# Adaptive-norm encoder: feed-forward layers, pooling branch and bidirectional chunked delta-rule scan

A Trainium2 kernel in Tile, and a series of changes to it. Each change is traced through the code, then its result is given.

The kernel is written as Python generators that `run_until` interleaves by estimated time; flags, the `held` set and the slots of tagged tiles order them, and Tile supplies the semaphores. Dense products run on TensorE as float32r high and low parts, accumulated in PSUM. The scan works per pair of group and feature block, in macros of eight 64-token chunks per direction: `scan_prep` builds decayed operands, `scan_inv` inverts the triangular blocks, and `scan_state` carries the state. The state of two heads sits as two diagonal 64x64 blocks in `SBD`, which is zeroed once. Each direction has its own PSUM bank, and the short-lived side products share two slots of tag "sM".

## The inputs

The reference program's inputs, by name, type and shape:

~~~text
x_prompt: float32 [1, 512, 1024]
x_sample: float32 [1, 1024, 1024]
c_prompt: float32 [1, 1024]
c_sample: float32 [1, 1024]
ada_w: float32 [1, 1024, 9216]
ada_b: float32 [1, 9216]
n1_pre: float32 [1, 1024]
n1_post: float32 [1, 1024]
f1_w1: float32 [1, 1024, 2816]
f1_w3: float32 [1, 1024, 2816]
f1_w2: float32 [1, 2816, 1024]
nm_pre: float32 [1, 1024]
nm_post: float32 [1, 1024]
w_in: float32 [1, 1024, 2464]
shift_mu: float32 [1, 1952]
pool_w: float32 [1, 4, 128, 128]
pool_scale: float32 [1, 512]
w0: float32 [1, 2, 512]
w2: float32 [1, 2, 64, 512]
a0: float32 [1, 2, 512]
a2: float32 [1, 2, 64, 512]
g2: float32 [1, 160, 512]
k_k: float32 [1, 512]
k_a: float32 [1, 512]
r_k: float32 [1, 512]
lnx_g: float32 [1, 512]
lnx_b: float32 [1, 512]
w_out: float32 [1, 1024, 1024]
n2_pre: float32 [1, 1024]
n2_post: float32 [1, 1024]
f2_w1: float32 [1, 1024, 2816]
f2_w3: float32 [1, 1024, 2816]
f2_w2: float32 [1, 2816, 1024]
~~~

## The kernel

This version passes the check below. Parts that the changes do not touch are left out, as marked.

~~~python
import math
from contextlib import ExitStack
import concourse.bass as bass
import concourse.tile as tile
from concourse import mybir
from concourse.masks import make_identity
from concourse._compat import with_exitstack
F32 = mybir.dt.float32
F32R = mybir.dt.float32r
I32 = mybir.dt.int32
AF = mybir.ActivationFunctionType
ALU = mybir.AluOpType
PSUM = bass.MemoryType.PSUM
DRAM = bass.MemoryType.DRAM
P = 128
D = 1024
KT = D // P
DFF = 2816
NF = DFF // P
TB = 512
L = 64
NC = TB // L
DECAY_C = math.exp(-0.5)
RMS_EPS = 1e-6
GN_EPS = 64e-5
L2_EPS = 1e-12
WINDOWS = (2, 4, 8, 16)
PAD = 8
AFTER_STATE = 200
AFTER_OTHER = 400
CHAIN_LEAD = 300
PRIO_INV, PRIO_PREP, PRIO_POST, PRIO_NORM, PRIO_ZFIN = -0.5, -0.5, 0.8, 0, 0.9
POOL_LATE = 4000
OUT_AT = 7
PIPE_LEAD = -300
GO, WAIT, CHAIN, PIPE = -1.0, -2.0, -3.0, -4.0
class Estimate:
    EXP = "Exp"
    def __init__(self):
        self.free = dict.fromkeys("VSGTY", 0.0)
        self.seen, self.rings, self.whole = {}, {}, set()
        self.last, self.table, self.moved = 0.0, None, 0.0
    def ring(self, t, key, bufs, whole=False):
        r = self.rings.setdefault(key, [])
        name = t.tensor.name
        if len(r) >= bufs:
            old = self.seen.pop(r.pop(0), [])
            self.seen[name] = [(0, 999, 0, 1 << 40) + e[4:] for e in old[-8:]]
        r.append(name)
        if whole:
            self.whole.add(name)
        return t
    def slot(self, key, bufs, n=1):
        r = self.rings.get(key, [])
        old = r[:max(0, len(r) + n - bufs)]
        return max([max(q[4], q[5]) + q[7] for t in old for q in self.seen.get(t, ())], default=0.0)
    def ready(self, ap):
        return max([q[4] + q[7] for q in self.seen.get(ap.tensor.name, ())], default=0.0)
    def box(self, ap):
        name = ap.tensor.name
        if name in self.whole:
            return name, 0, 999, 0, 1 << 40
        a = ap.ap
        ps = abs(a[0][0]) if len(a) > 1 else 1 << 40
        p0, f0 = divmod(ap.offset, ps)
        f1 = f0
        for st, n in list(a)[1:]:
# ... lines 68 to 72 left out
    def op(self, e, name, args, kw):
# ... lines 74 to 80 left out
        for (nm_, p0, p1, f0, f1), w in boxes:
            for q in self.seen.get(nm_, ()):
                if q[0] < p1 and p0 < q[1] and q[2] < f1 and f0 < q[3]:
                    t = max(q[4], q[5] if w else 0.0)
                    t0 = max(t0, t + (0.0 if e == "T" else 130.0) if e == q[6] else t + q[7])
        lat = 150.0
        if name == "dma_start":
            cost, t = 60.0, max(t0 + 1700.0, self.moved)
            self.moved = t + n * out.shape[0] / 90.0
            lat = self.moved + 1400.0 - t0 - cost
        elif e == "S":
            f = str(args[2]) if len(args) > 2 else ""
            cost = 85 + 0.833 * n + (190 if hasattr(kw.get("scale"), "tensor") else 0)
            t = "e" if "Exp" in f else "s" if ("Silu" in f or "Tanh" in f) else self.table
            if t != self.table:
                cost += 1280
                self.table = t
        elif e == "V":
            cost = 65 + 1.04 * n + (60 if name == "scalar_tensor_tensor" else 0)
        elif e == "G":
            cost = {"memset": 50 + n, "tensor_scalar": 217 + 1.05 * n, "tensor_copy": 200 + 3 * n}.get(name, 100 + 2.2 * n)
        else:
            l = args[1]
            k, m = l.shape[0], 1
            for q in l.shape[1:]:
                m *= q
            if name == "transpose":
                cost = 125.0
            elif "32r" in str(l.dtype):
                cost = n / 2.35
            elif m <= 4:
                cost = 0.57 * n
            elif n >= 128:
                cost = 2.1 * n
            elif n >= 64:
                cost = 125.0 if k <= 64 else 190.0 if m > 64 else 78.0
            else:
                cost = 130.0 if m > 64 else 55.0
            lat = 200.0
        self.t0_ = t0
        t1 = t0 + cost
        self.free[e] = t1
        if name == "dma_start":
            e = "D"
        else:
            self.last = max(self.last, t1 + lat)
        for (nm_, p0, p1, f0, f1), w in boxes:
            l = self.seen.setdefault(nm_, [])
            if w:
                l[:] = [q for q in l if not (p0 <= q[0] and q[1] <= p1 and f0 <= q[2] and q[3] <= f1)]
                l.append((p0, p1, f0, f1, t1, 0.0, e, lat))
            else:
                l.append((p0, p1, f0, f1, 0.0, t1, e, lat))
            if len(l) > 48:
                del l[:16]
class Queue:
    def __init__(self, est, key, eng):
        self.est, self.key, self.eng = est, key, eng
    def __getattr__(self, name):
        f = getattr(self.eng, name)
        def call(*args, **kw):
            self.est.op(self.key, name, args, kw)
            return f(*args, **kw)
        return call
def rev(ap):
    a = [list(x) for x in ap.ap]
    st, n = a[-1]
    a[-1] = [-st, n]
    return bass.AP(tensor=ap.tensor, offset=ap.offset + st * (n - 1), ap=a)
@with_exitstack
def encoder_kernel(ctx, tc, x_prompt, x_sample, c_prompt, c_sample, ada_w, ada_b, n1_pre, n1_post,
# ... lines 152 to 154 left out
    nc = tc.nc
    est = Estimate()
    V, S, G, T, SY = (Queue(est, *q) for q in (("V", nc.vector), ("S", nc.scalar), ("G", nc.gpsimd), ("T", nc.tensor),
                                               ("Y", nc.sync)))
    ctx.enter_context(tc.manual_schedule())
    uid = [0]
    def nm(s):
        uid[0] += 1
        return f"{s}{uid[0]}"
    cp = ctx.enter_context(tc.tile_pool(name="const", bufs=1))
    mp = ctx.enter_context(tc.tile_pool(name="main", bufs=1))
    pm = ctx.enter_context(tc.tile_pool(name="pmain", bufs=1, space=PSUM))
    ps = ctx.enter_context(tc.tile_pool(name="pside", bufs=1, space=PSUM))
    dp = ctx.enter_context(tc.tile_pool(name="scratch", bufs=1, space=DRAM))
    def ct(shape, dt=F32, name="c"):
        n = nm(name)
        return cp.tile(shape, dt, name=n, tag=n)
    def dt_(shape, name="d"):
        n = nm(name)
        return dp.tile(shape, F32, name=n, tag=n)
    def mt(shape, tag, bufs, dt=F32, pool=None):
        return est.ring((pool or mp).tile(shape, dt, name=nm(tag), tag=tag, bufs=bufs), (id(pool), tag), bufs)
    def pt(shape, tag, bufs, pool=None):
        return est.ring((pool or pm).tile(shape, F32, name=nm(tag), tag=tag, bufs=bufs), (id(pool), tag), bufs, True)
    class Proc:
        def __init__(self, gen, prio):
            self.gen, self.prio, self.ready, self.cond = gen, prio, est.free["T"], None
    procs = []
    def spawn(gen, prio):
        procs.append(Proc(gen, prio))
    def run_until(stop):
        while not stop():
            clock = est.free["T"]
            for p_ in procs:
                if p_.cond is not None and p_.cond():
                    p_.cond = None
                    p_.ready = max(p_.ready, clock)
            live = [p_ for p_ in procs if p_.cond is None]
            assert live
            now = [p_ for p_ in live if p_.ready <= clock]
            if now:
                p_ = min(now, key=lambda q: q.prio)
            else:
                p_ = min(live, key=lambda q: q.ready)
                est.free["T"] = p_.ready
            est.last = 0.0
            try:
                r = next(p_.gen)
            except StopIteration:
                procs.remove(p_)
                continue
            if callable(r):
                p_.cond = r
            elif isinstance(r, tuple):
                p_.ready = r[0]
            elif r == GO:
                p_.ready = 0.0
            elif r == PIPE:
                p_.ready = est.last - PIPE_LEAD
            elif r == CHAIN:
                p_.ready = est.last - CHAIN_LEAD
            else:
                p_.ready = max(est.last + (AFTER_STATE if p_.prio == 0 else AFTER_OTHER), est.free["T"] + (0.0 if r == WAIT else r))
    flags = set()
    def until(f):
        while f() > est.free["T"] + 100:
            yield (f(),)
    def banks(n=1):
        yield from until(lambda: est.slot((id(ps), "sM"), 2, n))
    def pick():
        now = est.free["T"]
        return V if max(now, est.free["V"]) + 600 <= max(now, est.free["G"]) + 1200 else G
    def there(*tiles):
        yield from until(lambda: max(est.ready(t) for t in tiles))
    def free(tag, bufs, *reads):
        yield from until(lambda: max([est.slot((id(None), tag), bufs)] + [est.ready(x) for x in reads]))
    def has(*k):
        return lambda: all(x in flags for x in k)
    def mm(out, lhsT, rhs, start=True, stop=True):
        T.matmul(out, lhsT, rhs, start=start, stop=stop, skip_group_check=True)
    def tr(out, in_, ident_):
        T.transpose(out, in_, ident_)
# ... lines 237 to 273 left out
    G.memset(edge, 1.0)
    for gi, w in enumerate(WINDOWS):
        for i in range(w // 2):
            G.memset(edge[:, gi, 0, i:i + 1], float(w) / float(w // 2 + i))
# ... lines 278 to 281 left out
    def rows_in(dst, r0, ap, n, q=SY):
        q.dma_start(dst[r0:r0 + n, :], ap.rearrange("(r q) -> r q", q=P))
    rows_in(rowsC, 0, c_prompt[0], 8, S)
    rows_in(rowsC, 8, c_sample[0], 8, S)
    pc_ = pt([P, TB], "y", 2)
    tr(pc_[:, 0:16], rowsC[0:16, :], ident[0:16, 0:16])
    S.activation(sc.rearrange("p k b -> p b k"), pc_[:, 0:16].rearrange("p (b k) -> p b k", b=2), AF.Silu)
# ... lines 289 to 301 left out
    def vector_loads():
# ... lines 303 to 308 left out
        todo += [(rowsA, 72 + 8 * i, v[0], 8) for i, v in
                 enumerate((n1_pre, n1_post, nm_pre, nm_post, n2_pre, n2_post))]
        todo += [(rowsB, 0, shift_mu[0, 0:15 * P], 15), None, (rowsB, 16, pool_scale[0], 4)]
        todo += [(rowsB, 20 + 8 * i, v[0].rearrange("d q -> (d q)"), 8) for i, v in enumerate((w0, a0))]
        todo += [(rowsB, 36 + 4 * i, v[0], 4) for i, v in enumerate((k_k, k_a, r_k, lnx_g, lnx_b))]
        for i, x in enumerate(todo):
            if x is None:
                SY.dma_start(rowsB[15:16, 0:32], shift_mu[0:1, 15 * P:15 * P + 32])
# ... lines 317 to 321 left out
    def vector_loads2():
        SY.dma_start(w2s, w2[0].rearrange("d r f -> (d r) f"))
        SY.dma_start(a2s, a2[0].rearrange("d r f -> (d r) f"))
        SY.dma_start(g2mu1[96:128, 0:1], shift_mu[0, 15 * P:15 * P + 32].rearrange("(p o) -> p o", o=1))
        V.tensor_scalar(g2muh[96:128], g2mu1[96:128], 0.5, None, op0=ALU.mult)
        V.tensor_scalar(g2mu1[96:128], g2mu1[96:128], -1.0, 1.0, op0=ALU.mult, op1=ALU.add)
# ... lines 328 to 367 left out
        def load(i):
            if i < len(items):
                g, kt = items[i]
                n = 2048 if g < 4 else 1024
                t = mt([P, 2048], "ada", 3, pool=pool)
                SY.dma_start(t[:, 0:n], ada_w[0, kt * P:(kt + 1) * P, g * 2048:g * 2048 + n])
                tiles[i] = t
# ... lines 375 to 414 left out
    class WStream:
        def __init__(self, items):
            self.items, self.raw, self.out = items, {}, {}
            self.i, self.nl, self.ns = 0, 0, 0
        def load(self, upto):
            while self.nl <= min(upto, len(self.items) - 1):
                t = mt([P, TB], "wraw", 5)
                vw, src = self.items[self.nl]
                SY.dma_start(t.rearrange("p (k f) -> p k f", k=vw), src)
                self.raw[self.nl] = t
                self.nl += 1
        def split(self, upto):
            while self.ns <= min(upto, len(self.items) - 1):
# ... lines 428 to 434 left out
                E = G if g_ < now + POOL_LATE or g_ < v_ else V
# ... lines 436 to 438 left out
        def get(self):
            i = self.i
            self.i += 1
            self.split(i + 3)
            self.load(i + 8)
            return self.out.pop(i)
    def cols(w, c0):
        v = w[0, :, c0:c0 + P].rearrange("(k p) f -> p k f", p=P)
        return [(4, v[:, 0:4, :]), (4, v[:, 4:8, :])]
# ... lines 448 to 465 left out
    NAHEAD = 5
    def z_order(ahead, tail):
        one = lambda cs: [("z", c, [i]) for i in range(2) for c in cs]
        n = len(zcols)
        o = one(range(ahead)) + [("z", c, [0, 1]) for c in range(ahead, n - tail)] + one(range(n - tail, n))
        o.insert(max(2 * ahead, 4), ("g",))
        return o
    def z_items(order):
        return [i for x in order if x[0] == "z" for i in cols(w_in, zcols[x[1]][2])]
# ... lines 475 to 479 left out
    held = set()
    def take(k):
        while k in held:
            yield lambda: k not in held
        held.add(k)
    def give(k):
        held.remove(k)
    def take_acc():
        free = lambda: [k for k in range(2 if tailp else 1) if ("acc", k) not in held]
        while not free():
            yield lambda: bool(free())
        k = free()[0]
        held.add(("acc", k))
        return k
    def rsqrt(x, n, tag="ry", bufs=2):
        t = mt([P, 16], "rt", 2)
        y = mt([P, 16], tag, bufs)
        V.tensor_scalar(t[:, 0:n].bitcast(I32), x.bitcast(I32), 1, None, op0=ALU.logical_shift_right)
        V.tensor_scalar(y[:, 0:n].bitcast(I32), t[:, 0:n].bitcast(I32), -1, 0x5F3759DF, op0=ALU.mult, op1=ALU.add)
        for _ in range(3):
            V.scalar_tensor_tensor(t[:, 0:n], y[:, 0:n], -0.5, x, ALU.mult, ALU.mult)
            V.tensor_tensor(t[:, 0:n], t[:, 0:n], y[:, 0:n], ALU.mult)
            V.scalar_tensor_tensor(y[:, 0:n], t[:, 0:n], 1.5, y[:, 0:n], ALU.add, ALU.mult)
        return y[:, 0:n]
    class Sumsq:
        def __init__(self, k=0):
            self.acc = self.pend = None
            self.k, self.pool = k, tailp[0] if k else mp
        def add(self, ap, eng=None):
            self.flush(eng)
            if self.acc is None:
                self.acc = mt([P, TB], "acc%d" % self.k, 1, pool=self.pool)
                S.activation(self.acc, ap, AF.Square)
            else:
                self.pend = mt([P, TB], "ss%d" % self.k, 1 + self.k, pool=self.pool)
                S.activation(self.pend, ap, AF.Square)
        def flush(self, eng=None):
            if self.pend is not None:
                (eng or pick()).tensor_tensor(self.acc, self.acc, self.pend, ALU.add)
                self.pend = None
        def finish(self):
            self.flush()
            pr = pt([P, TB], "y", 2)
            for j in range(4):
                mm(pr[:, j:j + 1], self.acc[:, j * P:(j + 1) * P], ones_col)
            ms = mt([P, 16], "ms", 2)
            V.tensor_scalar(ms[:, 0:4], pr[:, 0:4], 1.0 / D, RMS_EPS, op0=ALU.mult, op1=ALU.add)
            self.r = rsqrt(ms[:, 0:4], 4, "rstat", 6)
    def bcast(r):
        pb = pt([P, TB], "y", 2)
        for j in range(4):
            tr(pb[:, j * P:(j + 1) * P], r[:, j:j + 1].to_broadcast([P, P]), ident)
        rb = mt([P, TB], "rb", 1)
        S.activation(rb, pb, AF.Copy)
        return rb
    NB = 3
    GROUP = (1, 1, 0)
    xs = [dt_([KT, P, TB], "xs") for _ in range(NB)]
    XIN = (x_sample[0, 0:TB, :], x_sample[0, TB:2 * TB, :], x_prompt[0])
    YOUT = (y_sample[0, 0:TB, :], y_sample[0, TB:2 * TB, :], y_prompt[0])
# ... lines 540 to 543 left out
    def xload(src, kt):
        t = mt([P, TB], "xk", 3)
        S.dma_start(t, src[kt])
        return t
    def xget_of(src, k0=0, k1=KT):
        nxt = {kt: xload(src, kt) for kt in range(k0, k0 + 2)}
        def get(kt):
            if kt + 2 < k1:
                nxt[kt + 2] = xload(src, kt + 2)
            return nxt.pop(kt)
        return get
    def h_half(key, i, pool=None):
        hh, hl = (mt([P, 4, TB], f"{t}{i}", 1, F32R, pool) for t in ("hh", "hl"))
        hbuf.setdefault(key, []).extend((hh[:, kt, :], hl[:, kt, :]) for kt in range(4))
# ... lines 558 to 564 left out
        def scaled(kt):
            x = xget(kt)
            yield from there(x)
            t = mt([P, TB], "sq", 2)
            V.tensor_tensor(t, x, rb, ALU.mult)
            return t
# ... lines 571 to 593 left out
        def load(tt):
            xt = mt([P, D], "xst", 4, pool=pool)
            SY.dma_start(xt, XIN[b][tt * P:(tt + 1) * P, :])
            return xt
# ... lines 598 to 631 left out
    def mm3(out, w, h, sl, first, last):
        (wh, wl), (hh, hl) = w, h
        mm(out, wh[:, sl], hh, start=first, stop=False)
        yield GO
        mm(out, wh[:, sl], hl, start=False, stop=False)
        yield GO
        mm(out, wl[:, sl], hh, start=False, stop=last)
        yield GO
# ... lines 640 to 655 left out
    def take_y(pool):
        yield from take(("y", pool))
        pl, tag = pool if isinstance(pool, tuple) else (pool, "y")
        return mt([P, KT, TB], tag, 1, pool=pl)
    def post_gen(b, stage, y, sq, ci, ypool, last=False):
        g = GROUP[b]
        yield from take("norm")
# ... lines 663 to 748 left out
    def ffn_gen(b, which, key, on_h_free=None, ypool=None, insert=None):
# ... lines 750 to 791 left out
        def yacc(c):
            for d in range(KT):
                yield from ycol(c, d)
        def among(c):
            at = [(2 + d // 4, d % 4 * 2 + 1) for d in range(KT)] if c == 0 else \
                [(d // 2, 7 if d % 2 else 3 if d else 5) for d in range(KT)]
            def step(i, kt):
                if (i, kt) in at:
                    yield from ycol(c, at.index((i, kt)))
            return step
        NCH = NF // 2
# ... lines 803 to 818 left out
    GT = (TB, 2 * TB)
# ... lines 820 to 824 left out
    def z_tags(zp):
        if zp is None:
            return {"zraw": ("gh", 4), "zout": ("gl", 4), "zsum": ("gl", 4), "zsq": ("acc0", 1)}
        return {"zraw": ("zraw", NAHEAD), "zout": ("zout", 3), "zsum": ("zsum", 2), "zsq": ("zsq", 1)}
    def z_finish(g, blocks, kind, j, zt, zw_, so_, gt):
        TT = GT[g]
        NTT = TT // P
        Z = zs[g]
# ... lines 833 to 858 left out
        if kind == "gw":
            for jj in range(4):
                for i, b in enumerate(blocks):
# ... lines 862 to 864 left out
                    mm(pg, gt["w"][:, 0, sl], gt["g"][:, ts], stop=False)
                    mm(pg, gt["w"][96:128, 1, sl], gt["g2"][96:128, ts], start=False)
                    o = so_()
                    S.activation(o, pg, AF.Copy)
# ... lines 869 to 873 left out
        out = zo[:, 0:TT]
        pr = slice(96, 128) if kind == "g2" else slice(0, P)
        mcol1, mcolh = (g2mu1[96:128, 0:1], g2muh[96:128, 0:1]) if kind == "g2" else \
            (mu1[:, mi:mi + 1], muh[:, mi:mi + 1])
# ... lines 878 to 891 left out
        if kind == "v":
            vr = zw_("zsum")[:, 0:TT]
            S.activation(vr, rev(out), AF.Copy)
            for d, src in enumerate((out, vr)):
                for q in range(len(blocks)):
                    pz = pt([P, TB], "y", 2)
                    for tt in range(4):
                        tr(pz[:, tt * P:(tt + 1) * P], src[:, q * TB + tt * P:q * TB + (tt + 1) * P], ident)
# ... lines 900 to 905 left out
        if kind == "k":
# ... lines 907 to 910 left out
            yield WAIT
            pr_ = pt([P, TB], "y", 2)
            for tt in range(NTT):
                mm(pr_[:, 2 * tt:2 * tt + 2], sq[:, tt * P:(tt + 1) * P], bones2)
            ss = mt([P, 16], "ms", 2)
            V.tensor_scalar(ss[:, 0:2 * NTT], pr_[:, 0:2 * NTT], L2_EPS * L2_EPS, None, op0=ALU.max)
            r_ = rsqrt(ss[:, 0:2 * NTT], 2 * NTT)
            rbc = sq[:, 0:TT]
            V.tensor_copy(rbc.rearrange("p (t h f) -> p t h f", h=2, f=64),
                          r_.rearrange("p (t h) -> p t h", h=2).unsqueeze(3).to_broadcast([P, NTT, 2, 64]))
            yield WAIT
            for i, b in enumerate(blocks):
                pb = pt([P, TB], "y", 2)
                for t4 in range(4):
                    tt = i * 4 + t4
# ... lines 926 to 929 left out
    def zfin_gen(g, live):
        while True:
# ... lines 932 to 934 left out
            if f is None:
                zq.pop(0)
                held.discard("zfin")
                give(("y", None))
                flags.add(("z", g))
                return
# ... lines 941 to 944 left out
    def z_gen(g, order, blocks, keys, zp, on_h_free=None):
        TT = GT[g]
# ... lines 947 to 951 left out
        nraw = tags["zraw"][1]
        last = max(i for i, x in enumerate(order) if x[0] == "z" and 0 in x[2])
        zfree[0] = zp is not None
        for oi, x in enumerate(order):
            if x[0] != "z":
                gt["w"] = yield from take_y(None)
# ... lines 958 to 980 left out
                on_h_free()
            if todo[-1] == len(blocks) - 1:
                zq.append((1, z_finish(g, blocks, kind, j, zt, zw_, so_, gt)))
        zq.append(None)
    class ScanBufs:
        def __init__(self, sp):
            self.sp = sp
            f = lambda shape, n: sp.tile(shape, F32, name=nm(n), tag=n, bufs=1)
            self.AR = f([P, 2, 2, 4, 2, L], "AR")
            self.BKt = f([P, 2, 2, 4, P], "BKt")
            self.MU = f([P, 3, 32, L], "MU")
            self.MA, self.MR = self.MU[:, 0], self.MU[:, 1]
            self.UV = self.MU[:, 2].rearrange("p (g d c h) f -> p g d c h f", g=2, d=2, c=4)
            self.XN = f([P, 61, 32], "XN")
            self.iw = self.XN[0:64, 53:61, :].rearrange("p t s -> p (t s)")
            self.SBD = f([P, 2, P], "SBD")
            self.Pt = f([P, 2, 4, L + 1], "Pt")
            self.PL = f([P, 2, 2, 2, 4], "PL")
            self.bank = [ps.tile([P, TB], F32, name=nm("sb"), tag=f"s{d}", bufs=1) for d in range(2)]
            G.memset(self.SBD, 0.0)
            G.memset(self.Pt, 1.0)
            self.yT, self.bq = {}, {}
    GL = 4 * L
    def st_(sb, shape, tag, bufs=1):
        return mt(shape, tag, bufs, pool=sb.sp)
    def cview(ap):
        a = [list(x) for x in ap.ap]
        s_, n_ = a[-1]
        return bass.AP(tensor=ap.tensor, offset=ap.offset, ap=a[:-1] + [[s_ * L, n_ // L], [s_, L]])
    pairs = [(g, p) for g in (1, 0) for p in range(4)]
    macros = [(i, hf) for i, (g, p) in enumerate(pairs) for hf in range(GT[g] // GL // 2)]
    def scan_prep(sb):
        AR, BKt, UV, MU, Pt, PL = sb.AR, sb.BKt, sb.UV, sb.MU, sb.Pt, sb.PL
        rd = (lambda ap: ap, rev)
        groups = [(m, gi) for m in range(len(macros)) for gi in range(2)]
        def load(n):
# ... lines 1017 to 1025 left out
            t = 2 * hf + gi
            toks = [slice(b * GL, (b + 1) * GL) for b in (t, nblk - 1 - t)]
            ld["wa"] = st_(sb, [P, 2, GL], "in_wa")
            for i, k_ in enumerate(("w", "a")):
                for d in range(2):
                    SY.dma_start(ld["wa"][64 * d:64 * d + 64, i, :], Z[k_][0][64 * d:64 * d + 64, toks[d]])
            for k_ in ("k", "kk", "r"):
                ld[k_] = st_(sb, [P, 2, GL], "in_" + k_)
                for d in range(2):
                    SY.dma_start(ld[k_][:, d, :], Z[k_][p][:, toks[d]])
# ... lines 1036 to 1038 left out
        for n, (m, gi) in enumerate(groups):
# ... lines 1040 to 1042 left out
            nh = nblk // 2
            if ld is None:
                yield has(("zv", g, p))
                ld = load(n)
            yield from there(*ld.values())
            if hf == 0 and gi == 0:
                if i_ >= 2:
                    yield has(("post", i_ - 2))
                sb.bq[i_] = st_(sb, [P, GT[g]], "bq", 2)
            t = 2 * hf + gi
            blks = (t, nblk - 1 - t)
            fs = slice(p * P, (p + 1) * P)
            sg = st_(sb, [P, 2, GL], "sg")
            ta = st_(sb, [P, 2, GL], "ta")
            for i, (dst, wt, o) in enumerate(((sg, w2s, 0), (ta, a2s, 8))):
                for d in range(2):
                    rows = slice(64 * d, 64 * d + 64)
                    yield from banks()
                    pl = pt([P, TB], "sM", 2, pool=ps)
                    mm(pl[:, 0:GL], wt[rows, fs], ld["wa"][rows, i, :])
                    S.activation(dst[:, d, :], pl[:, 0:GL], AF.Tanh,
                                 bias=w0h[:, o + 4 * d + p:o + 4 * d + p + 1], scale=0.5)
                yield WAIT
            cs = st_(sb, [P, 2, GL], "cs")
            V.tensor_scalar(sg, sg, 0.5, 0.5, op0=ALU.mult, op1=ALU.add)
            for d in range(2):
                V.tensor_tensor_scan(rd[d](cs[:, d, :]), rst, rd[d](sg[:, d, :]), 0.0, ALU.mult, ALU.add)
            kd = ld["wa"]
            G.tensor_scalar(kd, ta, kah[:, p:p + 1], kam[:, p:p + 1], op0=ALU.mult, op1=ALU.add)
            yield WAIT
            pinv = sg
            S.activation(flat(pinv), flat(cs), AF.Exp, scale=DECAY_C)
            for d in range(2):
                S.activation(Pt[:, d, :, 1:], cview(rd[d](cs[:, d, :])), AF.Exp, scale=-DECAY_C)
            G.tensor_copy(PL[:, m % 2, gi], Pt[:, :, :, L])
            G.tensor_tensor(flat(kd), flat(kd), flat(ld["k"]), ALU.mult)
            V.scalar_tensor_tensor(flat(ta), flat(ta), 1.0, flat(ld["kk"]), ALU.add, ALU.mult)
            yield WAIT
            BK = st_(sb, [P, 4, 2, L], "cs")
            def bk(d):
                V.scalar_tensor_tensor(BK[:, :, 0, :], cview(rd[d](ta[:, d, :])), 0.5, cview(rd[d](pinv[:, d, :])),
                                       ALU.mult, ALU.mult)
                V.tensor_tensor(BK[:, :, 1, :], cview(rd[d](kd[:, d, :])), cview(rd[d](pinv[:, d, :])), ALU.mult)
# ... lines 1086 to 1097 left out
            for d in range(2):
                kk, r = rd[d](ld["kk"][:, d, :]), rd[d](ld["r"][:, d, :])
                V.scalar_tensor_tensor(AR[:, gi, d, :, 0, :], cview(kk), -1.0, Pt[:, d, :, 0:L], ALU.mult, ALU.mult)
                V.tensor_tensor(AR[:, gi, d, :, 1, :], cview(r), Pt[:, d, :, 1:], ALU.mult)
            for d in range(2):
                SY.dma_start(UV[64:128, gi, d].rearrange("l c h f -> l c (h f)"),
                             vtok[g][d][p][t * GL:(t + 1) * GL, :].rearrange("(c l) f -> l c f", l=L))
            for d in range(2):
                yield from banks()
                pk = pt([P, TB], "sM", 2, pool=ps)
                for c in range(4):
                    tr(pk[:, c * P:(c + 1) * P], BK[:, c, :, :].rearrange("p s l -> p (s l)"), ident)
                S.activation(BKt[:, gi, d].rearrange("p c f -> p (c f)"), pk, AF.Copy)
                yield WAIT
                yield from banks(2)
                pM = [pt([P, TB], "sM", 2, pool=ps) for h in range(2)]
                for c in range(4):
                    for h in range(2):
                        hs_ = slice(64 * h, 64 * h + 64)
                        mm(pM[h][:, c * P:(c + 1) * P], BK[hs_, c, :, :].rearrange("p s l -> p (s l)"),
                           AR[hs_, gi, d, c, :, :].rearrange("p s l -> p (s l)"))
                if d == 0:
                    bk(1)
                for h in range(2):
                    u0 = gi * 16 + d * 8 + h * 4
                    V.tensor_tensor(MU[:, 0:2, u0:u0 + 4, :].rearrange("p s c l -> p c s l"),
                                    pM[h].rearrange("p (c s l) -> p c s l", s=2, l=L),
                                    mask.unsqueeze(1).to_broadcast([P, 4, 2, L]), ALU.mult)
                if d == 0:
                    nld = load(n + 1)
                yield WAIT
            ld = nld
            flags.add(("ba", m, gi))
    def scan_inv(sb, gi):
        rows = slice(64 * gi, 64 * gi + 64)
        MA, N0, XS = sb.MA, sb.XN[rows, 0:32, :], sb.XN[rows, 32:48, :]
        tmp = sb.XN[rows, 48:53, :].rearrange("p t s -> p (t s)")
        two = lambda ap: ap.rearrange("p t (a s) -> p t a s", a=2)
        e_ = eyes[rows, 30:31]
        eye = bass.AP(tensor=e_.tensor, offset=e_.offset, ap=[list(e_.ap[0]), [-2, 16], [1, 32]])
        E = (V, G)[gi]
        for m in range(len(macros)):
            yield has(("ba", m, gi))
            yield from take("inv")
            U = slice(gi * 16, gi * 16 + 16)
            XG = sb.MU[0:64, 2, U, 0:32]
            diag = [MA[32 * q:32 * q + 32, U, 32 * q:32 * q + 32].rearrange("p u t -> p t u") for q in range(2)]
            S.activation(XS, eye, AF.Copy)
            for q in range(2):
                V.transpose(two(N0[32 * q:32 * q + 32]), diag[q].unsqueeze(2).to_broadcast([32, 32, 2, 16]))
            yield WAIT
            for j in range(31, 0, -1):
                lo = j // 2
                k_ = 16 - lo
                t3 = tmp[:, 0:k_ * j].rearrange("p (t s) -> p t s", s=j)
                E.tensor_tensor(t3, N0[:, j:j + 1, 0:j].to_broadcast([64, k_, j]),
                                XS[:, lo:16, j:j + 1].to_broadcast([64, k_, j]), ALU.mult)
                E.tensor_tensor(XS[:, lo:16, 0:j], XS[:, lo:16, 0:j], t3, ALU.add)
                if j % 3 == 1:
# ... lines 1157 to 1159 left out
            V.transpose(XG[0:32], MA[0:32, U, 0:32])
            yield WAIT
            yield from banks()
            pg = pt([P, TB], "sM", 2, pool=ps)
            for u in range(16):
                mm(pg[32:64, u * 32:u * 32 + 32], MA[0:32, gi * 16 + u, 32:64], XG[0:32, u, :])
            S.activation(XG[32:64], pg[32:64, :].rearrange("p (u i) -> p u i", i=32), AF.Copy)
            yield WAIT
            yield from banks()
            pe = pt([P, TB], "sM", 2, pool=ps)
            for u in range(16):
                mm(pe[0:32, u * 32:u * 32 + 32], XG[32:64, u, :], MA[32:64, gi * 16 + u, 32:64])
            S.activation(MA[0:32, U, 32:64], pe[0:32, :].rearrange("p (u i) -> p u i", i=32), AF.Copy)
            yield WAIT
            flags.add(("inv", m, gi))
            give("inv")
    def scan_state(sb, d):
        AR, BKt, UV, MA, MR, SBD, PL, bank = sb.AR, sb.BKt, sb.UV, sb.MA, sb.MR, sb.SBD, sb.PL, sb.bank[d]
        Wp = bank[0:64, 0:P]
        Up = bank[0:64, P:2 * P]
        for m, (i_, hf) in enumerate(macros):
            g, p = pairs[i_]
            nblk = GT[g] // GL
            nh = nblk // 2
            for c8 in range(8):
                gi, c = c8 // 4, c8 % 4
                if c == 0:
                    yield has(("inv", m, gi))
                zero = hf == 0 and c8 == 0
                lastc = hf == nh - 1 and c8 == 7
                us = [gi * 16 + d * 8 + h * 4 + c for h in range(2)]
                if not zero:
                    mm(Wp, AR[:, gi, d, c, 0, :], SBD[:, d, :], stop=False)
                for h in range(2):
                    mm(Wp[:, h * L:(h + 1) * L], MA[64:128, us[h], :], UV[64:128, gi, d, c, h, :], start=zero)
                wsb = sb.iw[:, d * P:(d + 1) * P]
                S.activation(wsb, Wp, AF.Copy)
                if not zero and not lastc:
                    s0p = st_(sb, [P, P], f"s0p{d}")
                    G.tensor_scalar(s0p, SBD[:, d, :], PL[:, m % 2, gi, d, c:c + 1], 0.0, op0=ALU.mult, op1=ALU.add)
                yield WAIT
                for h in range(2):
                    mm(Up[:, h * L:(h + 1) * L], MA[0:64, us[h], :], wsb[:, h * L:(h + 1) * L])
                S.activation(UV[0:64, gi, d, c].rearrange("p h f -> p (h f)"), Up, AF.Copy)
                yield WAIT
                if not lastc:
                    for h in range(2):
                        hs_ = slice(64 * h, 64 * h + 64)
                        mm(bank[hs_, 0:L], BKt[:, gi, d, c, hs_], UV[:, gi, d, c, h, :])
                yo = 256 + c * L
                if not zero:
                    mm(bank[:, yo:yo + L], SBD[:, d, :], AR[:, gi, d, c, 1, :], stop=False)
                for h in range(2):
                    mm(bank[64 * h:64 * h + 64, yo:yo + L], UV[:, gi, d, c, h, :], MR[:, us[h], :], start=zero)
                if not lastc:
                    for h in range(2):
                        hs_ = slice(64 * h, 64 * h + 64)
                        pl_ = PL[hs_, m % 2, gi, d, c:c + 1]
                        if zero:
                            V.tensor_scalar(SBD[hs_, d, hs_], bank[hs_, 0:L], pl_, None, op0=ALU.mult)
                        else:
                            V.scalar_tensor_tensor(SBD[hs_, d, hs_], bank[hs_, 0:L], pl_, s0p[hs_, hs_],
                                                   ALU.mult, ALU.add)
                if c == 3:
                    t = 2 * hf + gi
                    gb = t if d == 0 else nblk - 1 - t
                    if t == 0 and i_ not in sb.yT:
                        if i_ >= 1:
                            yield has(("post", i_ - 1))
                        if i_ not in sb.yT:
                            sb.yT[i_] = st_(sb, [P, GT[g]], "yT")
                    o = sb.yT[i_][:, gb * GL:(gb + 1) * GL]
                    if d == 1:
                        o = rev(o)
                    if t >= nh:
                        V.tensor_tensor(o, o, bank[:, 256:512], ALU.add)
                    else:
                        S.activation(o, bank[:, 256:512], AF.Copy)
                    flags.add(("st", m, gi, d))
                yield WAIT
    def scan_post(sb):
        for i_, (g, p) in enumerate(pairs):
            nblk = GT[g] // GL
            Z = zs[g]
            for t in range(nblk // 2, nblk):
# ... lines 1245 to 1248 left out
                flat = lambda x: x.rearrange("p b l -> p (b l)")
                gt_ = st_(sb, [P, 2, GL], "pg")
                vt = st_(sb, [P, 2, GL], "pv")
                SY.dma_start(gt_, two(Z["g"][p]))
                SY.dma_start(vt, two(Z["v"][p]))
                y, bv = two(sb.yT[i_]), two(sb.bq[i_])
                yield from banks(2)
                pc = pt([P, 2, GL], "sM", 2, pool=ps)
                pb = pt([P, 2, GL], "sM", 2, pool=ps)
                for b in range(2):
                    mm(pc[:, b, :], center, y[:, b, :])
                for b in range(2):
                    mm(pb[:, b, :], bones, bv[:, b, :])
                S.activation(y, pc, AF.Copy)
                sq = st_(sb, [P, 2, GL], "psq")
                S.activation(sq, y, AF.Square)
                S.activation(bv, pb, AF.Copy)
                yield WAIT
                yield from banks()
                pr = pt([P, TB], "sM", 2, pool=ps)
                sqf = flat(sq)
                for tt in range(4):
                    mm(pr[:, 2 * tt:2 * tt + 2], sqf[:, tt * P:(tt + 1) * P], bones2)
                var = mt([P, 16], "ms", 2)
                V.tensor_scalar(var[:, 0:8], pr[:, 0:8], 1.0 / 64, GN_EPS, op0=ALU.mult, op1=ALU.add)
# ... lines 1274 to 1278 left out
                G.tensor_tensor(vt, vt, bv, ALU.mult)
                yield from banks()
                pr = pt([P, 2, GL], "sM", 2, pool=ps)
                for tt in range(4):
                    tr(flat(pr)[:, tt * P:(tt + 1) * P], sqf[:, tt * P:(tt + 1) * P], ident)
# ... lines 1284 to 1286 left out
                G.tensor_tensor(y, y, gt_, ALU.mult)
                for i, gb in enumerate((lo, hi)):
                    b, o = (2, gb * GL) if g == 0 else (gb // 2, (gb % 2) * GL)
                    SY.dma_start(ms_[b][4 + p][:, o:o + GL], y[:, i, :])
# ... lines 1291 to 1294 left out
    def mload_gen(parts, pool=None):
        for key, b, k0, i, cond in parts:
            yield has(cond)
            yield from take("norm")
            h_half(key, i, pool)
            xget = xget_of(ms_[b], k0, k0 + 4)
            for kt in range(4):
# ... lines 1302 to 1307 left out
                yield WAIT
            give("norm")
    def wpool_gen(blocks):
        for b in blocks:
            yield has((("mp", b), 0))
        for j in range(KT):
            w = [ws.get()]
            for b in blocks:
                pz = yield from dense("u" if (j * len(blocks) + b) % 2 == 0 else "v", w, ("mp", b), n=4)
                o = mt([P, TB], "gh" if j % 2 == 0 else "gl", 4, F32R).bitcast(F32)
                S.activation(o, pz, AF.Copy)
                SY.dma_start(wp_[b][j], o)
        flags.add(("wp", blocks[0]))
# ... lines 1321 to 1333 left out
    def seq(*gens):
        for f in gens:
            yield from f()
    def then(cond, fn):
        yield cond
        yield from fn()
    def ysrc(which, b):
        y = ybuf[(which, b)]
        return lambda kt: y[:, kt, :]
# ... lines 1343 to 1356 left out
    def norm_last():
        spawn(then(has(("x3", 2)), lambda: prenorm(("h2", 2), stats[("x3", 2)], ysrc(0, 2), 6, 0)), PRIO_NORM)
    def wouts():
        yield lambda: bool(tailp)
        tp = tailp[0]
        yield from wout_gen(1, tp)
        spawn(then(has(("x3", 1), "wout"), lambda: prenorm(("h2", 1), stats[("x3", 1)], ysrc(0, 1), 6, 1, tp)), PRIO_NORM)
        yield from wout_gen(2, (tp, "y2"))
        flags.add("wout")
    with tc.tile_pool(name="early", bufs=1, reuse_waits="tile") as ep:
        with tc.tile_pool(name="ada", bufs=1, reuse_waits="tile") as ap:
# ... lines 1368 to 1374 left out
            def keep_x():
                vector_loads2()
                yield has((("h1", 0), 0))
                for kt in range(KT):
                    SY.dma_start(xs[0][kt], xy[:, kt, :])
                    yield 1000.0
            def mainA():
                spawn(seq(keep_x, lambda: ada_gen(ap, [1, 2, 3, 4], 5000), lambda: xin_gen(1, ap),
                          lambda: prenorm(("h1", 1), stats[("x1", 1)], None, 0, 1, ep),
                          lambda: xin_gen(2, ap)), 2)
                yield from ffn_gen(0, 1, ("h1", 0))
                spawn(then(has(("x2", 0)), lambda: prenorm(("hm", 0), stats[("x2", 0)], None, 3, 1)), PRIO_NORM)
                yield from ffn_gen(1, 1, ("h1", 1))
                flags.add("A")
            spawn(mainA(), 3)
            run_until(has("A", ("x1", 2)))
        with tc.tile_pool(name="zpool", bufs=1, reuse_waits="tile") as zp:
            spawn(then(has(("x2", 1)), lambda: prenorm(("hm", 1), stats[("x2", 1)], ysrc(1, 1), 3, 1, ep)), PRIO_NORM)
            def free_z():
                spawn(prenorm(("h1", 2), stats[("x1", 2)], None, 0, 0), PRIO_NORM)
            def mainB():
                yield from z_gen(1, zoS, [0, 1], [("hm", 0), ("hm", 1)], zp, free_z)
                yield from mainC()
            spawn(mainB(), 3)
            run_until(has(("z", 1)))
    with tc.tile_pool(name="late", bufs=1, reuse_waits="tile") as lp:
# ... lines 1401 to 1408 left out
    with tc.tile_pool(name="tail", bufs=1, reuse_waits="tile") as tp:
# ... lines 1410 to 1412 left out
_INS = ['x_prompt', 'x_sample', 'c_prompt', 'c_sample', 'ada_w', 'ada_b', 'n1_pre', 'n1_post', 'f1_w1', 'f1_w3',
        'f1_w2', 'nm_pre', 'nm_post', 'w_in', 'shift_mu', 'pool_w', 'pool_scale', 'w0', 'w2', 'a0', 'a2', 'g2',
        'k_k', 'k_a', 'r_k', 'lnx_g', 'lnx_b', 'w_out', 'n2_pre', 'n2_post', 'f2_w1', 'f2_w3', 'f2_w2']
_OUTS = [((1, 512, 1024), 'float32'), ((1, 1024, 1024), 'float32')]
def kernel(**inputs):
# ... lines 1418 to 1424 left out
    for name in _INS:
        a = _np.ascontiguousarray(inputs[name])
        arrays[f"in_{name}_dram"] = a
        args.append(nc.dram_tensor(f"in_{name}_dram", a.shape, _mybir.dt.from_np(a.dtype), kind="ExternalInput").ap())
    for i, (shape, dtype) in enumerate(_OUTS):
        dt = _mybir.dt.from_np(_np.dtype(dtype))
        args.append(nc.dram_tensor(f"out_{i}_dram", shape, dt, kind="ExternalOutput").ap())
# ... lines 1432 to 1436 left out
~~~

## The check

Each version is built for the chip and then run in the instruction-level simulator with its race detector on. The run must end, and the outputs must be finite and agree with the reference within bounds. A version can fail by a data race (a PSUM bank conflict among them), a semaphore race, a deadlock, NaN or inf, wrong values, a read of memory that it has not written, or a refusal by the build. The simulator fills memory that was never written with NaN and refuses most reads of bytes that still belong to an earlier tile. Tile gives a tile its slot at its first write; tiles of one tag take their slots in the order in which the code first writes them, while other ready work may be reordered; a deadlock over slots is found when the kernel is built.

## Change 1, to the kernel above

~~~diff
--- before.py
+++ after.py
@@ -1135,10 +1135,9 @@
         two = lambda ap: ap.rearrange("p t (a s) -> p t a s", a=2)
         e_ = eyes[rows, 30:31]
         eye = bass.AP(tensor=e_.tensor, offset=e_.offset, ap=[list(e_.ap[0]), [-2, 16], [1, 32]])
-        E = (V, G)[gi]
+        E = V
         for m in range(len(macros)):
             yield has(("ba", m, gi))
-            yield from take("inv")
             U = slice(gi * 16, gi * 16 + 16)
             XG = sb.MU[0:64, 2, U, 0:32]
             diag = [MA[32 * q:32 * q + 32, U, 32 * q:32 * q + 32].rearrange("p u t -> p t u") for q in range(2)]
@@ -1172,7 +1171,6 @@
             S.activation(MA[0:32, U, 32:64], pe[0:32, :].rearrange("p (u i) -> p u i", i=32), AF.Copy)
             yield WAIT
             flags.add(("inv", m, gi))
-            give("inv")
     def scan_state(sb, d):
         AR, BKt, UV, MA, MR, SBD, PL, bank = sb.AR, sb.BKt, sb.UV, sb.MA, sb.MR, sb.SBD, sb.PL, sb.bank[d]
         Wp = bank[0:64, 0:P]
~~~

The change puts the elimination loop of both scan_inv generators on VectorE and removes the "inv" token, so the two may interleave. Two things are to be checked: whether the regions N0, XS, tmp and XG of one gi are disjoint from those of the other, and whether each "sM" tile, pg or pe, is written and read before another generator can take its slot.

`rows = slice(64 * gi, 64 * gi + 64)` cuts `N0` (steps 0:32), `XS` (32:48) and `tmp` (48:53) out of `sb.XN`, so gi 0 owns partitions 0-63 and gi 1 owns 64-127. `tmp` holds 160 elements, and `k_ * j` peaks at 136 for j = 17. `XG` lies on partitions 0-63 for both, but over units 0-15 against 16-31. The printed `MA` accesses go through `U` or `gi * 16 + u`, and `sb.iw` begins at step 53. In the printed lines the two generators share no SBUF byte, so interleaving their VectorE instructions changes no operand.

Tag "sM" has two slots. After `yield from banks()` come the `pt` call, sixteen `mm` and the `S.activation` that reads the tile, with no yield between, for `pg` and for `pe`. When another generator runs, the tile's last reader is already in the code, so a later tile waits only on earlier instructions. Each 32-column piece takes one matmul, so repeated starts erase no sum. `has(("inv", m, gi))` gates each gi separately, so either may finish first.

Verdict: it passes the check.

Result: the version passed the check.

## Change 2, to the kernel above

~~~diff
--- before.py
+++ after.py
@@ -997,7 +997,6 @@
             self.Pt = f([P, 2, 4, L + 1], "Pt")
             self.PL = f([P, 2, 2, 2, 4], "PL")
             self.bank = [ps.tile([P, TB], F32, name=nm("sb"), tag=f"s{d}", bufs=1) for d in range(2)]
-            G.memset(self.SBD, 0.0)
             G.memset(self.Pt, 1.0)
             self.yT, self.bq = {}, {}
     GL = 4 * L
@@ -1055,11 +1054,12 @@
             sg = st_(sb, [P, 2, GL], "sg")
             ta = st_(sb, [P, 2, GL], "ta")
             for i, (dst, wt, o) in enumerate(((sg, w2s, 0), (ta, a2s, 8))):
-                for d in range(2):
+                yield from banks(2)
+                pls = [pt([P, TB], "sM", 2, pool=ps) for _ in range(2)]
+                for d, pl in enumerate(pls):
                     rows = slice(64 * d, 64 * d + 64)
-                    yield from banks()
-                    pl = pt([P, TB], "sM", 2, pool=ps)
                     mm(pl[:, 0:GL], wt[rows, fs], ld["wa"][rows, i, :])
+                for d, pl in enumerate(pls):
                     S.activation(dst[:, d, :], pl[:, 0:GL], AF.Tanh,
                                  bias=w0h[:, o + 4 * d + p:o + 4 * d + p + 1], scale=0.5)
                 yield WAIT
@@ -1208,7 +1208,9 @@
                         mm(bank[hs_, 0:L], BKt[:, gi, d, c, hs_], UV[:, gi, d, c, h, :])
                 yo = 256 + c * L
                 if not zero:
-                    mm(bank[:, yo:yo + L], SBD[:, d, :], AR[:, gi, d, c, 1, :], stop=False)
+                    for h in range(2):
+                        hs_ = slice(64 * h, 64 * h + 64)
+                        mm(bank[hs_, yo:yo + L], SBD[hs_, d, hs_], AR[hs_, gi, d, c, 1, :], stop=False)
                 for h in range(2):
                     mm(bank[64 * h:64 * h + 64, yo:yo + L], UV[:, gi, d, c, h, :], MR[:, us[h], :], start=zero)
                 if not lastc:
~~~

The change removes the memset of SBD, issues both Tanh matmuls of a pair before their activations, and splits the SBD-by-AR output matmul per head. Two things are to be checked: whether every element of SBD that a remaining instruction reads has been written, and whether the per-head matmuls into bank[hs_, yo:yo + L] leave each half ready for the UV matmul to accumulate.

With the memset gone, the writers of the state are the two VectorE instructions on `SBD[hs_, d, hs_]`: partitions 0-63 with columns 0-63, and 64-127 with 64-127. Two 64x64 blocks per direction get no write. The output matmuls now read only `SBD[hs_, d, hs_]`, but `mm(Wp, AR[:, gi, d, c, 0, :], SBD[:, d, :], stop=False)` still reads all 128x128, and so does the `G.tensor_scalar` that fills `s0p`. In the first macro, `zero` holds only at c8 = 0; at c8 = 1 both readers run with only the diagonal blocks written.

The per-head outputs go to partitions 0-63 and 64-127. Each start clears has-written bits only in its own quadrants, and the UV matmul with `start=zero`, which is False there, adds to its half, so this place holds.

The `SBD` read at c8 = 1 reaches bytes that still belong to an earlier tile, and the simulator refuses it. A chip would multiply those leftovers into `Wp` across heads, which gives wrong values unless they happen to be zero.

Verdict: it reads memory that it has not written, or goes out of bounds.

Result: the version read memory that it had not written, or went out of bounds.

~~~text
RuntimeError: Attempt to read data for sbuf tensor SBD1970_9077 (id: 1547) accessed memory that's potentially conflicting with
  - zraw1841_8544 (line 176, id: 1439)
~~~

## Change 3, on top of change 1

~~~diff
--- before.py
+++ after.py
@@ -1055,11 +1055,12 @@
             sg = st_(sb, [P, 2, GL], "sg")
             ta = st_(sb, [P, 2, GL], "ta")
             for i, (dst, wt, o) in enumerate(((sg, w2s, 0), (ta, a2s, 8))):
-                for d in range(2):
+                yield from banks(2)
+                pls = [pt([P, TB], "sM", 2, pool=ps) for _ in range(2)]
+                for d, pl in enumerate(pls):
                     rows = slice(64 * d, 64 * d + 64)
-                    yield from banks()
-                    pl = pt([P, TB], "sM", 2, pool=ps)
                     mm(pl[:, 0:GL], wt[rows, fs], ld["wa"][rows, i, :])
+                for d, pl in enumerate(pls):
                     S.activation(dst[:, d, :], pl[:, 0:GL], AF.Tanh,
                                  bias=w0h[:, o + 4 * d + p:o + 4 * d + p + 1], scale=0.5)
                 yield WAIT
~~~

The change takes two "sM" tiles at once in scan_prep and issues both w or a matmuls before the two Tanh activations. Two things are to be checked: whether both tiles in pls can hold "sM" slots together until their activations have read them, and whether each pl meets the rows, dst half and w0h bias column of its own d.

`pt([P, TB], "sM", 2, pool=ps)` is called twice for `pls`, and the tag has two slots of 512 fp32, one bank each. From those calls through the second `S.activation` there is no yield, so no other generator can ask for an "sM" slot in between. Each tile is released by its own Tanh, and that Tanh reads from PSUM only the product of its own matmul; neither waits on an "sM" tile that is asked for later. Both tiles are live together, so they occupy different banks. The stationary operands `wt[rows, fs]` sit on partitions 0-63 and 64-127, two row tiles of the array, and writing different banks they do not collide.

The first loop recomputes `rows` from its own d, and `enumerate(pls)` gives tile d the product of `wt[rows, fs]` and `ld["wa"][rows, i, :]`. The second loop enumerates the same list, so tile d goes to `dst[:, d, :]` with bias column `o + 4 * d + p`: 0-7 for `sg`, 8-15 for `ta`. `rows` is not used there. Each half gets its own product and bias.

Verdict: it passes the check.

Result: the version passed the check.

## Change 4, on top of change 3

~~~diff
--- before.py
+++ after.py
@@ -993,7 +993,7 @@
             self.UV = self.MU[:, 2].rearrange("p (g d c h) f -> p g d c h f", g=2, d=2, c=4)
             self.XN = f([P, 61, 32], "XN")
             self.iw = self.XN[0:64, 53:61, :].rearrange("p t s -> p (t s)")
-            self.SBD = f([P, 2, P], "SBD")
+            self.SBD = f([P, 2, L], "SBD")
             self.Pt = f([P, 2, 4, L + 1], "Pt")
             self.PL = f([P, 2, 2, 2, 4], "PL")
             self.bank = [ps.tile([P, TB], F32, name=nm("sb"), tag=f"s{d}", bufs=1) for d in range(2)]
@@ -1136,9 +1136,10 @@
         two = lambda ap: ap.rearrange("p t (a s) -> p t a s", a=2)
         e_ = eyes[rows, 30:31]
         eye = bass.AP(tensor=e_.tensor, offset=e_.offset, ap=[list(e_.ap[0]), [-2, 16], [1, 32]])
-        E = V
+        E = (V, G)[gi]
         for m in range(len(macros)):
             yield has(("ba", m, gi))
+            yield from take("inv")
             U = slice(gi * 16, gi * 16 + 16)
             XG = sb.MU[0:64, 2, U, 0:32]
             diag = [MA[32 * q:32 * q + 32, U, 32 * q:32 * q + 32].rearrange("p u t -> p t u") for q in range(2)]
@@ -1172,10 +1173,12 @@
             S.activation(MA[0:32, U, 32:64], pe[0:32, :].rearrange("p (u i) -> p u i", i=32), AF.Copy)
             yield WAIT
             flags.add(("inv", m, gi))
+            give("inv")
     def scan_state(sb, d):
         AR, BKt, UV, MA, MR, SBD, PL, bank = sb.AR, sb.BKt, sb.UV, sb.MA, sb.MR, sb.SBD, sb.PL, sb.bank[d]
         Wp = bank[0:64, 0:P]
         Up = bank[0:64, P:2 * P]
+        heads = [(h, slice(64 * h, 64 * h + 64)) for h in range(2)]
         for m, (i_, hf) in enumerate(macros):
             g, p = pairs[i_]
             nblk = GT[g] // GL
@@ -1188,13 +1191,14 @@
                 lastc = hf == nh - 1 and c8 == 7
                 us = [gi * 16 + d * 8 + h * 4 + c for h in range(2)]
                 if not zero:
-                    mm(Wp, AR[:, gi, d, c, 0, :], SBD[:, d, :], stop=False)
+                    for h, hs_ in heads:
+                        mm(Wp[:, h * L:(h + 1) * L], AR[hs_, gi, d, c, 0, :], SBD[hs_, d, :], start=h == 0, stop=False)
                 for h in range(2):
                     mm(Wp[:, h * L:(h + 1) * L], MA[64:128, us[h], :], UV[64:128, gi, d, c, h, :], start=zero)
                 wsb = sb.iw[:, d * P:(d + 1) * P]
                 S.activation(wsb, Wp, AF.Copy)
                 if not zero and not lastc:
-                    s0p = st_(sb, [P, P], f"s0p{d}")
+                    s0p = st_(sb, [P, L], f"s0p{d}")
                     G.tensor_scalar(s0p, SBD[:, d, :], PL[:, m % 2, gi, d, c:c + 1], 0.0, op0=ALU.mult, op1=ALU.add)
                 yield WAIT
                 for h in range(2):
@@ -1202,23 +1206,20 @@
                 S.activation(UV[0:64, gi, d, c].rearrange("p h f -> p (h f)"), Up, AF.Copy)
                 yield WAIT
                 if not lastc:
-                    for h in range(2):
-                        hs_ = slice(64 * h, 64 * h + 64)
+                    for h, hs_ in heads:
                         mm(bank[hs_, 0:L], BKt[:, gi, d, c, hs_], UV[:, gi, d, c, h, :])
                 yo = 256 + c * L
                 if not zero:
-                    mm(bank[:, yo:yo + L], SBD[:, d, :], AR[:, gi, d, c, 1, :], stop=False)
-                for h in range(2):
-                    mm(bank[64 * h:64 * h + 64, yo:yo + L], UV[:, gi, d, c, h, :], MR[:, us[h], :], start=zero)
+                    for h, hs_ in heads:
+                        mm(bank[hs_, yo:yo + L], SBD[hs_, d, :], AR[hs_, gi, d, c, 1, :], stop=False)
+                for h, hs_ in heads:
+                    mm(bank[hs_, yo:yo + L], UV[:, gi, d, c, h, :], MR[:, us[h], :], start=zero)
                 if not lastc:
-                    for h in range(2):
-                        hs_ = slice(64 * h, 64 * h + 64)
-                        pl_ = PL[hs_, m % 2, gi, d, c:c + 1]
-                        if zero:
-                            V.tensor_scalar(SBD[hs_, d, hs_], bank[hs_, 0:L], pl_, None, op0=ALU.mult)
-                        else:
-                            V.scalar_tensor_tensor(SBD[hs_, d, hs_], bank[hs_, 0:L], pl_, s0p[hs_, hs_],
-                                                   ALU.mult, ALU.add)
+                    pl_ = PL[:, m % 2, gi, d, c:c + 1]
+                    if zero:
+                        V.tensor_scalar(SBD[:, d, :], bank[:, 0:L], pl_, None, op0=ALU.mult)
+                    else:
+                        V.scalar_tensor_tensor(SBD[:, d, :], bank[:, 0:L], pl_, s0p, ALU.mult, ALU.add)
                 if c == 3:
                     t = 2 * hf + gi
                     gb = t if d == 0 else nblk - 1 - t
~~~

The change stores SBD and s0p as one 64-column block per head, splits their matmuls by head, and restores the "inv" token and the V/G split. Two things are to be checked: whether the two Wp matmuls, from different partition halves and with start only on the first, leave both column halves correct, and whether every access to SBD and s0p fits the compact layout.

`Wp = bank[0:64, 0:P]`, so both new matmuls write partitions 0-63 of one bank: columns 0-63 for h = 0, columns 64-127 for h = 1. Their operands `AR[hs_, ...]` and `SBD[hs_, d, :]` start at partition 0 and at partition 64, which puts them on two row tiles of the array. The bits would fit: the start of h = 0 clears both quadrants, h = 1 overwrites, and the `MA` products add. But the two are adjacent on TensorE with no reader between, so nothing makes the second wait for the first to complete. The Trainium skill's TensorE page has matmuls of different row tiles running concurrently, and its PSUM page forbids two such tiles writing one bank and quadrant at once.

The compact layout holds: `SBD` has 64 columns per direction, `s0p` is `[P, L]`, and the updates cover 128x64.

At c8 = 1 of the first macro, where `zero` is first False, the pair races on the bank of `Wp`; with 64 columns each, a chip raises a PSUM collision.

Verdict: it fails with a data race.

Result: the version failed with a data race.

~~~text
PsumBankConflict: PSUM bank conflict (core 0): PE WRITE(sb1973_9080) and the earlier PE WRITE(sb1973_9080) both use PSUM bank 4, partitions 0-31, and nothing orders them: the earlier instruction is PE instruction #5048 and engine PE is only synchronized with PE instructions through #5025. PSUM collision: two Tensor Engine matmuls from different row tiles (stationary operands at SBUF partitions 0 and 64, tiling mode 64x64) write the same PSUM bank quadrant (partitions 0-63 and 0-63) without ordering. The PE array runs different row tiles of one tiling mode concurrently; on trn2 this is NRT error 1004 (PSUM_COLLISION) at 4 or more fp32 columns per matmul and silently wrong sums at 1-2 columns. Order the two with a semaphore wait, or put them on different banks. (neuron-cc's scheduler fences such pairs, in a pass concourse does not run; Tile serializes the accesses to each PSUM bank.)
[cut]
~~~

## Change 5, on top of change 3

~~~diff
--- before.py
+++ after.py
@@ -1136,9 +1136,10 @@
         two = lambda ap: ap.rearrange("p t (a s) -> p t a s", a=2)
         e_ = eyes[rows, 30:31]
         eye = bass.AP(tensor=e_.tensor, offset=e_.offset, ap=[list(e_.ap[0]), [-2, 16], [1, 32]])
-        E = V
+        E = (V, G)[gi]
         for m in range(len(macros)):
             yield has(("ba", m, gi))
+            yield from take("inv")
             U = slice(gi * 16, gi * 16 + 16)
             XG = sb.MU[0:64, 2, U, 0:32]
             diag = [MA[32 * q:32 * q + 32, U, 32 * q:32 * q + 32].rearrange("p u t -> p t u") for q in range(2)]
@@ -1172,10 +1173,12 @@
             S.activation(MA[0:32, U, 32:64], pe[0:32, :].rearrange("p (u i) -> p u i", i=32), AF.Copy)
             yield WAIT
             flags.add(("inv", m, gi))
+            give("inv")
     def scan_state(sb, d):
         AR, BKt, UV, MA, MR, SBD, PL, bank = sb.AR, sb.BKt, sb.UV, sb.MA, sb.MR, sb.SBD, sb.PL, sb.bank[d]
         Wp = bank[0:64, 0:P]
         Up = bank[0:64, P:2 * P]
+        heads = [(h, slice(64 * h, 64 * h + 64)) for h in range(2)]
         for m, (i_, hf) in enumerate(macros):
             g, p = pairs[i_]
             nblk = GT[g] // GL
@@ -1207,7 +1210,9 @@
                         mm(bank[hs_, 0:L], BKt[:, gi, d, c, hs_], UV[:, gi, d, c, h, :])
                 yo = 256 + c * L
                 if not zero:
-                    mm(bank[:, yo:yo + L], SBD[:, d, :], AR[:, gi, d, c, 1, :], stop=False)
+                    for h in range(2):
+                        hs_ = slice(64 * h, 64 * h + 64)
+                        mm(bank[hs_, yo:yo + L], SBD[hs_, d, hs_], AR[hs_, gi, d, c, 1, :], stop=False)
                 for h in range(2):
                     mm(bank[64 * h:64 * h + 64, yo:yo + L], UV[:, gi, d, c, h, :], MR[:, us[h], :], start=zero)
                 if not lastc:
~~~

The change restores the "inv" token and the V/G split in scan_inv, and computes the SBD-by-AR output term with one matmul per head. Two things are to be checked: whether the blocks of SBD that the per-head matmuls skip are zero at every step, and whether each start on bank[hs_, yo:yo + L] leaves the other head's partial sum open to accumulation.

`G.memset(self.SBD, 0.0)` covers all 128 partitions and both directions. The later writers, `V.tensor_scalar` and `V.scalar_tensor_tensor`, name only `SBD[hs_, d, hs_]`, that is partitions 0-63 with columns 0-63 and 64-127 with 64-127. The other two 64x64 blocks stay zero at every chunk. In the full product, output row f of head h sums over 128 partitions, of which the 64 outside `hs_` contribute zero, so a contraction over `hs_` alone gives the same value.

For h = 0 the output is on partitions 0-63, for h = 1 on 64-127. The Trainium skill's PSUM page limits what a start clears to the quadrants written, so the start of h = 1 touches quadrants 2 and 3 and leaves the bits of h = 0 set. Then the UV matmuls run with `start=zero`, False on this path, and add to each half. The starts also clear bits of finished columns, not their data. The two row tiles write different quadrants, so they do not collide, and both sums come out whole.

Verdict: it passes the check.

Result: the version passed the check.
